# A change to a kernel

A Trainium2 kernel in raw Bass. Each change is traced through the code before it is run; then its result is given, and at the end why.

## The inputs

From the reference program:

~~~python
D_MODEL = 1024
BATCH = 1
SEQ = 1024
DEPTH = 1
DEC_BATCH = 8
DEC_SEQ = 8
PAST_LEN = 4096
PAGE_SIZE = 128
HEAD_DIM = 64
MIX_WIDTH = D_MODEL
RWKV_WIDTH = MIX_WIDTH // 2
ATTN_WIDTH = MIX_WIDTH - RWKV_WIDTH
RWKV_HEADS = RWKV_WIDTH // HEAD_DIM
ATTN_HEADS = ATTN_WIDTH // HEAD_DIM
DECAY_LORA = 32
AAA_LORA = 32
GATE_LORA = 96
RWKV_PROJ = 3 * RWKV_WIDTH + DECAY_LORA + AAA_LORA + GATE_LORA
IN_PROJ = RWKV_PROJ + 3 * ATTN_WIDTH
DILATED = ((128, 1), (512, 4), (2048, 16))
WIN_MAX = 2048
ROPE_THETA = 10000.0
N_GROUPS = 4
EXPERTS_PER_GROUP = 8
N_EXPERTS = N_GROUPS * EXPERTS_PER_GROUP
TOP_K_INNER = 2
EXPERT_FF = 256
PLE_DIM = 256
RMS_EPS = 1e-6
LNX_EPS = 1e-5 * HEAD_DIM
NEG_INF = -1e30
kernel_name = 'hymba_rwkv7_dilated_hmoe_step'
~~~

The reference program's inputs, by name, type and shape:

~~~text
x_prompt: float32 [1, 1024, 1024]
x_sample: float32 [8, 8, 1024]
cache_k_win: float32 [1, 8, 2048, 8, 64]
cache_v_win: float32 [1, 8, 2048, 8, 64]
state_wkv: float32 [1, 8, 8, 64, 64]
state_shift: float32 [1, 8, 1696]
p_prompt: float32 [1, 1, 1024, 256]
p_sample: float32 [1, 8, 8, 256]
norm_mix: float32 [1, 1024]
w_in: float32 [1, 1024, 3232]
mu_shift: float32 [1, 1696]
decay_w0: float32 [1, 512]
decay_w2: float32 [1, 32, 512]
iclr_a0: float32 [1, 512]
iclr_a2: float32 [1, 32, 512]
gate_g2: float32 [1, 96, 512]
k_k: float32 [1, 512]
k_a: float32 [1, 512]
r_k: float32 [1, 8, 64]
lnx_w: float32 [1, 512]
lnx_b: float32 [1, 512]
attn_out_norm: float32 [1, 512]
w_out: float32 [1, 1024, 1024]
norm_ffn: float32 [1, 1024]
router_group_w: float32 [1, 1024, 4]
router_group_b: float32 [1, 4]
router_expert_w: float32 [1, 1024, 32]
router_expert_b: float32 [1, 32]
expert_w_gate: float32 [1, 32, 1024, 256]
expert_w_up: float32 [1, 32, 1024, 256]
expert_w_down: float32 [1, 32, 256, 1024]
norm_ple: float32 [1, 1024]
ple_gate_w: float32 [1, 1024, 1024]
ple_proj: float32 [1, 256, 1024]
norm_final: float32 [1024]
~~~

## The kernel

This version passes the check below. Parts that the changes do not touch are left out, as marked.

~~~python
import numpy as np
import concourse.bass as bass
from concourse import mybir
from contextlib import ExitStack
D = 1024
KD = D // 128
S = 1024
NB, NT = 8, 8
TS = NB * NT
T = S + TS
CW = 64
NC = S // CW
# ... lines 13 to 19 left out
TT = 9
# ... lines 21 to 31 left out
for _n, _k in (("norm_mix", 8), ("mu_r", 4), ("mu_k", 4), ("mu_v", 4), ("mu_l", 2), ("w0", 4), ("a0", 4),
# ... lines 33 to 37 left out
def dyn(ap, i):
    return ap[:, bass.ds(i, 1)]
# ... lines 40 to 52 left out
def raw_out(act, bank, n, raw, rows=128):
# ... lines 54 to 60 left out
def inputs(nc, g):
    with ExitStack() as ctx:
        sb = lambda n, s: ctx.enter_context(nc.sbuf_tensor(n, s, f32))
        sem = g.sems["inputs"].__getitem__
        bank = g.bank
# ... lines 66 to 75 left out
        with nc.Block() as block:
            @block.sync
            def _(sp):
# ... lines 79 to 85 left out
                sp.dma_start(g.ones[:, :], g.d_ones).then_inc(params, 16)
# ... lines 87 to 89 left out
                sp.dma_start(g.edges[:, :, :], g.d_edges).then_inc(g.sems["early"]["edges"], 16)
                sp.dma_start(g.wwa0[:, :], g.d_w2a2[:, 0:128]).then_inc(g.sems["early"]["wwa_in0"], 16)
                for q, i in (("k", 1), ("r", 0), ("v", 2)):
                    sp.dma_start(g.w3[:, 1024 * i:1024 * i + 1024].rearrange("p (k c) -> p k c", k=KD), g.d_wrkv[0, i]).then_inc(g.sems["early"]["w3_" + q], 16)
# ... lines 94 to 100 left out
            def _(act):
# ... lines 102 to 110 left out
                def root(n):
                    a, w = CHUNKS[n]
                    act.wait_ge(meaned, n + 1)
                    act.activation(rstd[:, a:a + w], rstd[:, a:a + w], ACT.Sqrt).then_inc(rooted, 1)
# ... lines 115 to 139 left out
            def _(pe):
                def sums(n):
                    a, w = CHUNKS[n]
                    for k in range(KD):
                        m = KD * n + k
                        pe.wait_ge(squared, m + 1)
                        pe.matmul(bank[n][:, 0:w], g.ones[:, :], sq[:, m % 4, 0:w], start=(k == 0), stop=(k == KD - 1)).then_inc(summed, 1)
# ... lines 147 to 165 left out
                pe.wait_ge(g.sems["early"]["w3_k"], 16)
                pe.wait_ge(meaned, 3)
                for n, (a, w) in enumerate(CHUNKS):
                    for k in range(KD):
                        mm = pe.matmul(bank[n][:, 0:w], g.w3[:, 128 * (KD + k):128 * (KD + k) + 128], g.uT[:, k, a:a + w], start=(k == 0), stop=(k == KD - 1))
                    mm.then_inc(g.sems["early"]["k_mm"], 1)
            @block.vector
            def _(dve):
# ... lines 174 to 176 left out
                def norm(n):
                    a, w = CHUNKS[n]
                    dve.wait_ge(summed, KD * (n + 1))
                    dve.tensor_scalar(rstd[:, a:a + w], bank[n][:, 0:w], 1.0 / D, RMS_EPS, ALU.mult, ALU.add).then_inc(meaned, 1)
# ... lines 181 to 210 left out
                dve.wait_ge(g.sems["early"]["edges"], 16)
# ... lines 212 to 218 left out
def rwkv(nc, g):
    with ExitStack() as ctx:
        sb = lambda n, s: ctx.enter_context(nc.sbuf_tensor(n, s, f32))
        w3 = g.w3[:, :].rearrange("p (i k c) -> p i k c", i=3, k=KD)
        wqkv = g.w3[:, :].rearrange("p (k i c) -> p k i c", i=3, k=KD)
# ... lines 224 to 244 left out
        bank = g.bank
# ... lines 246 to 285 left out
        before = lambda j: j - 1 if j >= 1 else None
        after = lambda j: j + 1 if j + 1 < J else None
# ... lines 288 to 307 left out
        s = g.sems["rwkv"] | g.sems["early"]
# ... lines 309 to 314 left out
        with nc.Block() as block:
            @block.sync
            def _(sp):
                def load_w3(q, j):
                    sp.dma_start(w3[:, KIND[q], :, :], g.d_wrkv[j, KIND[q]]).then_inc(s["w3_" + q], 16)
# ... lines 320 to 334 left out
                for j in range(-1, J + 1):
# ... lines 336 to 362 left out
                    if jn == J - 1:
                        for q in "rkv":
                            sp.wait_ge(s[q + "_mm"], 3 * J)
                        sp.dma_start(g.w3[:, :], g.d_wqkv[0].rearrange("p k i c -> p (k i c)")).then_inc(g.qkv_in, 16)
# ... lines 367 to 373 left out
            def _(pe):
# ... lines 375 to 386 left out
                def project(q, n, p, out, rows):
                    a, w = CHUNKS[n]
                    for kd in rows:
                        mm = pe.matmul(out[:, 0:w], w3[:, KIND[q], kd, :], g.uT[:, kd, a:a + w], start=(kd == 0), stop=(kd == KD - 1))
# ... lines 391 to 522 left out
                def between(j):
                    jn, jp = after(j), before(j)
                    ahead, behind = jn is not None, jp is not None
# ... lines 526 to 537 left out
                    if ahead and j <= 0:
# ... lines 539 to 541 left out
                    for n in range(3):
                        if ahead and n:
# ... lines 544 to 546 left out
                    if behind and ahead or j == J - 1:
                        centers(jp)
                    for n in range(6):
                        if ahead and j >= 0 and n >= 2:
# ... lines 551 to 560 left out
                    for n in range(6):
                        if ahead:
# ... lines 563 to 567 left out
                        if ahead and n == 1:
# ... lines 569 to 572 left out
                        if ahead and n == 3:
# ... lines 574 to 578 left out
                    for n in range(4):
                        if ahead:
# ... lines 581 to 720 left out
            def _(act):
# ... lines 722 to 737 left out
                def between(j):
                    jn, jp = after(j), before(j)
                    ahead, behind, own = jn is not None, jp is not None, 0 <= j < J
                    def lora(n):
                        a, w = CHUNKS[n]
                        for q in "wa":
                            act.wait_ge(s[q + "_mm"], 3 * jn + n + 1)
                            act.activation((lw if q == "w" else icl)[:, a:a + w], bank[job_bank(j, q, n)][:, 0:w], ACT.Sigmoid,
                                           bias=param("w0" if q == "w" else "a0", jn)).then_inc(s[q + "_ev"], 1)
# ... lines 747 to 774 left out
                    if own and not ahead:
                        query_out()
                    if ahead:
# ... lines 778 to 780 left out
                    if ahead and jn:
# ... lines 782 to 784 left out
                    if ahead:
                        lora(1)
                        lora(2)
                    if own and ahead:
# ... lines 789 to 804 left out
                    if ahead and not jn:
# ... lines 806 to 808 left out
                    if ahead:
# ... lines 810 to 812 left out
                    if behind:
                        act.wait_ge(s["d_eps"], jp + 1)
                        act.activation(stat[:, :], stat[:, :], ACT.Sqrt).then_inc(s["d_root"], 1)
# ... lines 816 to 818 left out
                    if ahead:
# ... lines 820 to 827 left out
                    if ahead:
# ... lines 829 to 832 left out
                    if ahead:
                        act.wait_ge(s["a_max"], jn + 1)
                        act.activation(kstat[:, :], kstat[:, :], ACT.Sqrt).then_inc(s["a_root"], 1)
                    if own:
                        side(("turned", 1))
                    if ahead:
# ... lines 839 to 842 left out
                    if ahead:
# ... lines 844 to 848 left out
                    if ahead:
# ... lines 850 to 858 left out
                    if ahead:
# ... lines 860 to 865 left out
                    if ahead:
# ... lines 867 to 889 left out
            def _(dve):
# ... lines 891 to 927 left out
                def between(j):
                    jn, jp = after(j), before(j)
                    ahead, behind, own = jn is not None, jp is not None, 0 <= j < J
# ... lines 931 to 947 left out
                    if own:
# ... lines 949 to 957 left out
                        if ahead:
# ... lines 959 to 963 left out
                    if ahead and not own:
                        scan(jn, 0)
                    if ahead:
# ... lines 967 to 970 left out
                    if ahead:
# ... lines 972 to 980 left out
                    if ahead:
# ... lines 982 to 988 left out
                    if ahead:
# ... lines 990 to 1004 left out
                    if ahead:
# ... lines 1006 to 1011 left out
                    if ahead:
# ... lines 1013 to 1016 left out
                    if ahead:
# ... lines 1018 to 1025 left out
                    if ahead:
# ... lines 1027 to 1029 left out
                    if ahead:
# ... lines 1031 to 1126 left out
def attention(nc, g):
    with ExitStack() as ctx:
        sb = lambda n, s: ctx.enter_context(nc.sbuf_tensor(n, s, f32))
        bank = g.bank
# ... lines 1131 to 1134 left out
        w3 = g.w3[:, :].rearrange("p (k i c) -> p k i c", i=3, k=KD)
# ... lines 1136 to 1147 left out
        kc = g.cache[:, :].rearrange("p (b n) -> p b n", b=NB)
        vc = g.cache[:, :].rearrange("p (b k c) -> p b k c", b=NB, k=KB)
        s = g.sems["attention"]
# ... lines 1151 to 1155 left out
        TURNS = [(0, 4), (4, 4), (8, 3)]
# ... lines 1157 to 1178 left out
        with nc.Block() as block:
            @block.sync
            def _(sp):
                sp.dma_start(count[:, :], g.d_count).then_inc(s["count_in"], 16)
                sp.dma_start(g.cache[:, :], g.d_kcj[0]).then_inc(s["k_in"], 16)
                for j in range(J):
# ... lines 1185 to 1195 left out
                    sp.dma_start(g.cache[:, :], g.d_vcj[j]).then_inc(s["vc_in"], 16)
                    if j + 1 < J:
                        sp.wait_ge(s["v_mm"], 4 * j + 4)
                        sp.dma_start(w3[:, :, :, :], g.d_wqkv[j + 1]).then_inc(s["q_w"], 16)
# ... lines 1200 to 1202 left out
                    if j + 1 < J:
                        sp.wait_ge(s["d_valued"], j + 1)
                        sp.dma_start(g.cache[:, :], g.d_kcj[j + 1]).then_inc(s["k_in"], 16)
# ... lines 1206 to 1225 left out
            def _(pe):
                def project(j):
# ... lines 1228 to 1231 left out
                    for i in range(2 if j else 0):
                        for n, (a, w) in enumerate(CHUNKS):
                            if i and n:
                                pe.wait_ge(free[n - 1], uses(n - 1) * j)
                            for k in range(KD):
                                mm = pe.matmul(bank[QK[i][n]][:, 0:w], w3[:, k, i, :], g.uT[:, k, a:a + w], start=(k == 0), stop=(k == KD - 1))
# ... lines 1238 to 1243 left out
                def value_tiles(j, p, tiles):
                    t0, m, b = VJ[p]
                    for t in tiles:
                        rows = min(128, T - 128 * t)
                        for k in range(KD):
                            mm = pe.matmul(bank[b][0:rows, 128 * (t - t0):128 * (t - t0) + 128],
                                           g.uT[:, k, 128 * t:128 * t + rows], w3[:, k, 2, :], start=(k == 0), stop=(k == KD - 1))
# ... lines 1251 to 1579 left out
G, EPG, NE, FF = 4, 8, 32, 256
CAP = 128
# ... lines 1582 to 1586 left out
CAPS = [128] * 10 + [96] * 12 + [64] * 10
BASE = [sum(CAPS[:e]) for e in range(NE)]
SINGLES, PAIRED = CAPS.index(64), list(range(CAPS.index(64), NE, 2))
TURNS = [(e,) for e in range(SINGLES - 4 * len(PAIRED))]
for n, e in enumerate(PAIRED):
    TURNS += [(len(TURNS) - n + i,) for i in range(4)] + [(e, e + 1)]
NU = len(TURNS)
# ... lines 1594 to 1596 left out
rows_in = lambda u: sum(CAPS[e] for e in TURNS[u])
pairs_to = lambda u: sum(len(places) == 2 for places in TURNS[:u + 1])
gathers_to = lambda u: sum(len(TURNS[n]) for n in range(u % NX, u + 1, NX))
WSIZE = 2 * KD * FF + 2 * D
def rows_of(t):
    return min(128, T - 128 * t)
def split_weights(x):
    gate, up, down = x[:, 0:KD * FF], x[:, KD * FF:2 * KD * FF], x[:, 2 * KD * FF:WSIZE]
    cols = lambda v: v.rearrange("p (k f) -> p k f", k=KD)
    return cols(gate), cols(up), down.rearrange("p (f d) -> p f d", f=2)
# ... lines 1607 to 1611 left out
def load_chosen_up(sp, g, slot, e, loaded):
    wg, wu, _ = slot
    at = bass.ds(e, 1)
    sp.dma_start(wg, g.d_weg[at].rearrange("o (p k) f -> p (o k) f", p=128)).then_inc(loaded, 16)
    sp.dma_start(wu, g.d_weu[at].rearrange("o (p k) f -> p (o k) f", p=128)).then_inc(loaded, 16)
def load_chosen_down(sp, g, slot, e, loaded):
    sp.dma_start(slot[2], g.d_wed[bass.ds(e, 1)].rearrange("o (f p) d -> p (o f) d", p=128)).then_inc(loaded, 16)
def feed_forward(nc, g):
    with ExitStack() as ctx:
        sb = lambda n, s, d=f32: ctx.enter_context(nc.sbuf_tensor(n, s, d))
        bank = g.bank
        wo = g.wo
        w0, w1, w3 = g.w01[:, 0:WSIZE], g.w01[:, WSIZE:2 * WSIZE], sb("we3", [128, WSIZE])
        weights = [split_weights(x) for x in (w0, w1, g.cache[:, 0:WSIZE], w3[:, :])]
        gain, junk = w1[:, 0:D], w1[:, D:2 * D]
        wr = w1[:, 2 * D:2 * D + KD * WR].rearrange("p (k n) -> p k n", k=KD)
        pp = w3[:, 0:2 * D].rearrange("p (k n) -> p k n", k=2)
        pT = w3[:, 2 * D:2 * D + 2 * T].rearrange("p (k t) -> p k t", k=2)
        at = 2 * D + 2 * T
        iota, upper = w3[:, at:at + 128], w3[:, at + 128:at + 256]
        w4, w32, br = w3[:, at + 256:at + 256 + G], w3[:, at + 260:at + 260 + NE], w3[:, at + 292:at + 292 + G + NE]
        fixed, key = w3[:, at + 330:at + 330 + NE], w3[:, at + 362:at + 362 + NE]
        counted = w3[:, at + 1470:at + 1470 + NE]
        counts = w3[:, at + 1430:at + 1430 + NE]
        chosen = w3[:, at + 400:at + 400 + NE * NE].rearrange("p (r e) -> p r e", r=NE)
        xn = g.w3[:, :].rearrange("p (i d) -> p i d", i=3)
        xg = g.xg = [xn[:, i, :] for i in range(NX)]
        xnT = g.cache[:, 8 * D:10 * D].rearrange("p (i k q) -> p i k q", i=2, k=KD)
        xT = g.xT = [xnT[:, i, :, :] for i in range(2)]
        yo = g.yo = g.cache[:, 6 * D:8 * D].rearrange("p (i d) -> p i d", i=2)
        place = [g.cache[:, a:a + TT * 128].rearrange("p (t q) -> p t q", t=TT) for a in (8 * D, 6 * D)]
        gated = g.gated = sb("gated", [128, 2, 2, 2 * CAP])
        sg_rows = [gated[:, 0, i, :] for i in range(2)]
        sg_, hT = ([gated[:, a, i, :].rearrange("p (f q) -> p f q", f=2) for i in range(2)] for a in range(2))
        small = gated[:, :, :, :].rearrange("p a i q -> p (a i q)")
# ... lines 1647 to 1663 left out
        s = g.sems["feed_forward"]
# ... lines 1665 to 1667 left out
        with nc.Block() as block:
            @block.sync
            def _(sp):
# ... lines 1671 to 1687 left out
                for u in range(turn_of(IN_TURN[NE - NW - 1]) + 2):
                    for m in (load_of[e] + NW for e in TURNS[u]):
                        if m < NE:
                            which = sp.value_load(order[0:1, IN_TURN[m]:IN_TURN[m] + 1], min_val=0, max_val=NE - 1)
                            sp.wait_ge(s["up"], u + 1)
                            load_chosen_up(sp, g, weights[m % NW], which, w_in[m % NW])
                    for m in (load_of[e] + NW for e in TURNS[u - 1] if u):
                        if m < NE:
                            which = sp.value_load(order[0:1, IN_TURN[m]:IN_TURN[m] + 1], min_val=0, max_val=NE - 1)
                            sp.wait_ge(s["down"], u)
                            load_chosen_down(sp, g, weights[m % NW], which, wd_in[m % NW])
                sp.wait_ge(s["down"], turn_of(IN_TURN[NE - 4]) + 1)
                for k in range(KD):
                    if k == WSIZE // D:
                        sp.wait_ge(s["up"], turn_of(IN_TURN[NE - 3]) + 1)
                    sp.dma_start(g.wp[:, k, :], g.d_pgate[128 * k:128 * k + 128, :]).then_inc(g.wp_in[k], 16)
            @block.gpsimd
            def _(pool):
                pool.memset(g.h[64:128, TT - 1, :], 0.0).then_inc(s["zeroed"], 1)
                for i in range(3):
                    pool.wait_ge(kept[i], 16 * len(range(i, TT, 3)))
                pool.wait_ge(s["idx"], 1)
                for u, places in enumerate(TURNS):
                    if u == next(n for n, places in enumerate(TURNS) if max(places) >= NW):
                        pool.wait_ge(s["idx"], 2)
                    if u >= NX:
                        pool.wait_ge(s["x_turned"], u - NX + 1)
                    for i, e in enumerate(places):
# ... lines 1716 to 1721 stand in the diff
                    r = rows_of(t)
                    for part, rows in ((0, g.rwT), (1, g.attT)):
                        if t == TT - 1:
                            if t:
                                pe.wait_ge(s["evicted"], 4 * (t - 1) + 2 * part + 2)
                            for k in range(J):
                                for i in range(2):
                                    mm = pe.matmul(bank[2 * part][TS * i:TS * i + TS, :], rows[:, k, S:T], wo[:, J * part + k, 512 * i:512 * i + 512],
                                                   start=(k == 0), stop=(k == J - 1))
                            mm.then_inc(s["projected"], 2)
                            continue
                        for i in range(2):
                            if t:
                                pe.wait_ge(s["evicted"], 4 * (t - 1) + 2 * part + i + 1)
                            for k in range(J):
                                if t == 0 and i == 0:
                                    if part == 0:
                                        if k == 0:
                                            pe.wait_ge(g.rw_in, 16)
# ... lines 1741 to 1775 left out
                def rank():
                    pe.wait_ge(s["counted"], 1)
                    pe.matmul(bank[4][:, 0:TT * NE], upper, cnt, start=True, stop=False)
                    pe.matmul(bank[4][:, 0:TT * NE], g.ones[:, :], pre[:, 0:TT, :], start=False, stop=True)
                    pe.matmul(bank[5][:, 0:NE], g.ones[:, :], pre[:, TT, :], start=True, stop=True).then_inc(s["ranked"], 1)
# ... lines 1781 to 1786 left out
                def gather_turn(u):
                    n = rows_in(u)
                    pe.wait_ge(xg_in[u % NX], 16 * gathers_to(u))
                    if u >= 1:
                        pe.wait_ge(s["xev"], u)
# ... lines 1792 to 1794 left out
                    mm.then_inc(s["x_turned"], 1)
                def up(u):
                    pe.wait_ge(s["xev"], u + 1)
# ... lines 1798 to 1814 left out
                    mm.then_inc(s["up"], 1)
                def hidden_turn(u):
                    pe.wait_ge(s["gated"], pairs_to(u))
                    for f in range(2):
                        mm = pe.transpose(bank[6 + u % 2][:, 128 * f:128 * f + 128], sg_rows[u % 2][:, 128 * f:128 * f + 128], g.ident[:, :])
                    mm.then_inc(s["h_turned"], 1)
                def down(u):
# ... lines 1822 to 1824 left out
                    if u >= 2:
                        pe.wait_ge(s["yev"], u - 1)
# ... lines 1827 to 1833 left out
                    mm.then_inc(s["down"], 1)
                for t in range(TT):
                    r = rows_of(t)
                    mm = pe.matmul(bank[7][0:r, 128 + t:129 + t], g.sqsum[:, 128 * t:128 * t + r], g.ones[:, 0:1], start=True, stop=True)
# ... lines 1838 to 1863 left out
                for u in range(NU):
                    up(u)
                    if u + 1 < NU:
                        gather_turn(u + 1)
                    if u >= 1:
                        down(u - 1)
                    if len(TURNS[u]) == 2:
                        hidden_turn(u)
                down(NU - 1)
            @block.scalar
            def _(act):
                def embed_out(t):
                    r = rows_of(t)
                    act.wait_ge(s["p_done"], t + 1)
                    for i in range(2):
                        b = 2 * (t % 2)
                        made = bank[b + i][:, :] if t < TT - 1 else bank[b][TS * i:TS * i + TS, :]
                        last = act.activation(ple_p[0:r, t, 512 * i:512 * i + 512], made, ACT.Copy)
                    last.then_inc(s["p_out"], 1)
                def turned_out(t):
                    act.wait_ge(s["turned"], t + 1)
                    if t >= 2:
                        act.wait_ge(s["logits"], t - 1)
                    for i in range(2):
                        last = act.activation(xnT[:, t % 2, 4 * i:4 * i + 4, :].rearrange("p k q -> p (k q)"), bank[4 + i][:, :], ACT.Copy)
                    last.then_inc(s["evac"], 1)
                def result(u):
                    n, row = rows_in(u), BASE[TURNS[u][0]]
# ... lines 1892 to 1901 stand in the diff
                act.wait_ge(s["zeroed"], 1)
                for t in range(TT):
                    act.wait_ge(s["added"], t + 1)
                    act.activation(junk, g.h[:, t, :], ACT.Square, accum_out=g.ss[:, t:t + 1]).then_inc(s["squared"], 1)
                    act.wait_ge(s["f_meaned"], t + 1)
                    act.activation(ffn[:, t:t + 1], ffn[:, t:t + 1], ACT.Sqrt).then_inc(s["f_rooted"], 1)
                    if t >= 1:
                        turned_out(t - 1)
                embed_out(0)
                embed_out(1)
                turned_out(TT - 1)
                embed_out(2)
                embed_out(3)
                act.wait_ge(s["shifted"], 1)
                act.activation(eg, eg, ACT.Exp).then_inc(s["exped"], 1)
                embed_out(4)
                embed_out(5)
                act.wait_ge(s["shifted"], 2)
                act.activation(dl, dl, ACT.Exp).then_inc(s["exped"], 1)
                for t in range(6, TT):
                    embed_out(t)
                for u in range(NU):
                    act.wait_ge(s["up"], u + 1)
                    if u >= 2:
                        act.wait_ge(s["h"], u - 1)
                    if len(TURNS[u]) == 2:
                        act.activation(sg_rows[u % 2], bank[6 + u % 2][:, 0:256], ACT.Silu).then_inc(s["silu"], 1)
                    else:
                        n = rows_in(u)
                        act.activation(sg_[u % 2][:, :, 0:n], bank[6 + u % 2][:, 0:256].rearrange("p (f q) -> p f q", f=2)[:, :, 0:n], ACT.Silu).then_inc(s["silu"], 1)
                    if u >= 1:
                        result(u - 1)
                result(NU - 1)
                act.wait_ge(s["stored0"], 16 * -(-NU // 2))
                act.wait_ge(s["stored1"], 16 * (NU // 2))
            @block.vector
            def _(dve):
# ... lines 1939 to 1962 left out
                def normed(t):
                    x = ffn[:, t:t + 1]
                    dve.wait_ge(s["squared"], t + 1)
                    dve.tensor_scalar(x, g.ss[:, t:t + 1], 1.0 / D, RMS_EPS, ALU.mult, ALU.add).then_inc(s["f_meaned"], 1)
# ... lines 1967 to 2073 left out
                def first_rows(k):
# ... lines 2075 to 2083 left out
                    op(dve.tensor_copy(g.first_row[:, k, :], t2))
# ... lines 2085 to 2106 left out
                def gather_out(u):
                    n = rows_in(u)
                    dve.wait_ge(s["x_turned"], u + 1)
                    if u >= 2:
                        dve.wait_ge(s["up"], u - 1)
                    for c in range(2):
                        last = dve.tensor_copy(xT[u % 2][:, 4 * c:4 * c + 4, 0:n], bank[4 + c][:, :].rearrange("p (k q) -> p k q", k=4)[:, :, 0:n])
                    last.then_inc(s["xev"], 1)
                gather_out(0)
                ordered()
                gates()
                for u in range(NU):
                    n = rows_in(u)
                    if u + 1 < NU:
                        gather_out(u + 1)
                    dve.wait_ge(s["silu"], u + 1)
                    if len(TURNS[u]) == 2:
                        dve.tensor_tensor(sg_rows[u % 2], sg_rows[u % 2], bank[6 + u % 2][:, 256:512], ALU.mult).then_inc(s["gated"], 1)
                        dve.wait_ge(s["h_turned"], pairs_to(u))
                        if u >= 2:
                            dve.wait_ge(s["down"], u - 1)
                        dve.tensor_copy(hT[u % 2].rearrange("p f q -> p (f q)"), bank[6 + u % 2][:, 0:256]).then_inc(s["h"], 1)
                    else:
                        if u >= 2:
                            dve.wait_ge(s["down"], u - 1)
                        dve.tensor_tensor(hT[u % 2][:, :, 0:n], sg_[u % 2][:, :, 0:n],
                                          bank[6 + u % 2][:, 256:512].rearrange("p (f q) -> p f q", f=2)[:, :, 0:n], ALU.mult).then_inc(s["h"], 1)
                    if u in (1, 2):
# ... lines 2135 to 2140 stand in the diff
        bank = g.bank
        weights = [split_weights(x) for x in (g.cache[:, 0:WSIZE], sb("lw1", [128, WSIZE])[:, :])]
        idx, tok = sb("l_idx", [128, NE], i32), sb("l_tok", [128, TT], i32)
        xg, y = g.w3[:, 0:D], [g.w3[:, D * (i + 1):D * (i + 2)] for i in range(2)]
        yo, xT = g.cache[:, 6 * D:7 * D], g.cache[:, 7 * D:8 * D].rearrange("p (k q) -> p k q", k=KD)
        silu, hT = (g.cache[:, 8 * D + 256 * i:8 * D + 256 * i + 256].rearrange("p (f q) -> p f q", f=2) for i in range(2))
        now, here = g.now, sb("l_here", [128, 2, TT])
        weight, local, row = sb("l_weight", [128, 2, TT]), sb("l_local", [128, 2, TT]), sb("l_row", [128, 2, TT], i32)
        s = g.sems["later_passes"]
        most = nc.values_load(g.most[0:1, 0:1], min_val=0, max_val=T)
        def one_pass(p):
            with nc.Block() as block:
                @block.gpsimd
                def _(pool):
                    for n, semaphore in s.items():
                        if n not in ("scat", "x_in", "y0", "y1"):
                            pool.sem_clear(semaphore)
            with nc.Block() as block:
                @block.sync
# ... lines 2160 to 2165 left out
                def _(pool):
                    pool.wait_ge(s["tok_in"], 16)
                    pool.wait_ge(s["zero_in"], 16)
                    for k in range(2):
                        for t in range(TT):
                            pool.indirect_dma_start(g.table[:, :], bass.IndirectOffsetOnAxis(g.slot_a[:, k, t:t + 1], 0), tok[:, t:t + 1], None).then_inc(s["scat"], 16)
                    pool.wait_ge(s["scat"], p * (16 * 2 * TT))
            with nc.Block() as block:
                @block.sync
                def _(sp):
                    sp.dma_start(idx[:, :], g.table[0:SLOTS, :].rearrange("(p n) o -> p (n o)", p=128)[:, bass.ds(p * NE, NE)]).then_inc(s["idx_in"], 16)
                    for e in range(NE):
                        if e >= 2:
                            sp.wait_ge(s["down"], e - 1)
                        load_expert(sp, g, weights[e % 2], e, s[f"w{e % 2}"], s[f"w{e % 2}"])
                @block.gpsimd
                def _(pool):
                    pool.wait_ge(s["idx_in"], 16)
                    for e in range(NE):
                        if e:
                            pool.wait_ge(s["turned"], e)
                        pool.indirect_dma_start(xg, None, g.xn[:, :], bass.IndirectOffsetOnAxis(idx[:, e:e + 1], 0)).then_inc(s["x_in"], 16)
                @block.tensor
                def _(pe):
                    for e in range(NE):
                        pe.wait_ge(s["x_in"], p * (16 * NE) - 16 * (NE - e - 1))
                        if e:
                            pe.wait_ge(s["xev"], e)
# ... lines 2194 to 2197 left out
                        pe.wait_ge(s["xev"], e + 1)
# ... lines 2199 to 2205 left out
                        mm.then_inc(s["up"], 1)
                        pe.wait_ge(s["h"], e + 1)
                        if e:
                            pe.wait_ge(s["yev"], e)
# ... lines 2210 to 2212 left out
                        mm.then_inc(s["down"], 1)
                @block.scalar
                def _(act):
                    for e in range(NE):
                        act.wait_ge(s["up"], e + 1)
                        act.activation(silu[:, :, :].rearrange("p f q -> p (f q)"), bank[2][:, 0:256], ACT.Silu).then_inc(s["silu"], 1)
                        act.wait_ge(s["down"], e + 1)
                        if e:
                            act.wait_ge(s["stored"], 16 * e)
                        for c in range(2):
                            last = act.activation(yo[:, 512 * c:512 * c + 512], bank[4 + c][:, :], ACT.Copy)
                        last.then_inc(s["yev"], 1)
                        act.wait_ge(s["yev"], e + 1)
                        act.dma_start(g.yb2[e * CAP:(e + 1) * CAP, :], yo).then_inc(s["stored"], 16)
                    act.wait_ge(s["stored"], 16 * NE)
                @block.vector
                def _(dve):
                    for e in range(NE):
# ... lines 2231 to 2233 left out
                        last.then_inc(s["xev"], 1)
                        dve.wait_ge(s["silu"], e + 1)
                        dve.tensor_tensor(hT[:, :, :].rearrange("p f q -> p (f q)"), silu[:, :, :].rearrange("p f q -> p (f q)"),
                                          bank[2][:, 256:512], ALU.mult).then_inc(s["h"], 1)
            with nc.Block() as block:
                @block.vector
                def _(dve):
# ... lines 2241 to 2247 left out
                    for n in range(2 * TT):
                        t, k = n // 2, n % 2
                        dve.wait_ge(s[f"y{n % 2}"], p * (16 * TT) - 16 * (TT - n // 2 - 1))
                        dve.scalar_tensor_tensor(out=g.h[:, t, :], in0=y[n % 2], scalar=weight[:, k, t:t + 1], in1=g.h[:, t, :],
                                                 op0=ALU.mult, op1=ALU.add).then_inc(s["combined"], 1)
                        dve.drain()
                @block.gpsimd
                def _(pool):
                    pool.wait_ge(s["rows"], 1)
                    for n in range(2 * TT):
                        t, k = n // 2, n % 2
                        if n >= 2:
                            pool.wait_ge(s["combined"], n - 1)
                        pool.indirect_dma_start(y[n % 2], None, g.yb2[:, :], bass.IndirectOffsetOnAxis(row[:, k, t:t + 1], 0)).then_inc(s[f"y{n % 2}"], 16)
        with nc.If(most > 0):
            with nc.Fori(1, PASSES) as p:
                one_pass(p)
def finish(nc, g):
    with ExitStack() as ctx:
        sb = lambda n, s: ctx.enter_context(nc.sbuf_tensor(n, s, f32))
# ... lines 2268 to 2278 stand in the diff
        c = PC["norm_ple"]
        with nc.Block() as block:
            @block.sync
            def _(sp):
                sp.dma_start(fgain, g.d_final_gain).then_inc(gain_in, 16)
                for t in range(TT):
                    r = rows_of(t)
                    sp.wait_ge(y_ready, t + 1)
                    sp.dma_start(g.o_y[128 * t:128 * t + r, :], g.h[0:r, t, :]).then_inc(outs, 16)
# ... lines 2288 to 2297 stand in the diff
                def combine(t):
                    for k in range(2):
                        n = 2 * t + k
                        dve.wait_ge(y_in[n % 4], 16 * (n // 4 + 1))
                        dve.scalar_tensor_tensor(out=g.h[:, t, :], in0=y[n % 4], scalar=g.weight[:, k, t:t + 1], in1=g.h[:, t, :],
                                                 op0=ALU.mult, op1=ALU.add).then_inc(combined, 1)
                        dve.drain()
                def normalise(t):
                    x = rstd[:, t:t + 1]
                    dve.wait_ge(squared, t + 1)
                    dve.tensor_scalar(x, sq[:, t:t + 1], 1.0 / D, RMS_EPS, ALU.mult, ALU.add).then_inc(meaned, 1)
                    dve.wait_ge(rooted, t + 1)
                    dve.reciprocal(x, x)
                    dve.drain()
                    if t >= 2:
                        dve.wait_ge(turned, t - 1)
                    dve.tensor_scalar(un[:, t % 2, :], g.h[:, t, :], x, None, ALU.mult).then_inc(normed, 1)
                def turned_out(t):
                    dve.wait_ge(turned, t + 1)
# ... lines 2317 to 2327 left out
                for t in range(TT):
# ... lines 2329 to 2338 left out
                    dve.tensor_scalar(rout[0:r, t:t + 1], ss[0:r, t:t + 1], 1.0 / D, RMS_EPS, ALU.mult, ALU.add).then_inc(y_meaned, 1)
# ... lines 2340 to 2360 left out
                    if t < TT - 1:
                        for i in range(2):
                            for k in range(KD):
                                if t == 0 and i == 0:
                                    pe.wait_ge(g.wp_in[k], 16)
                                mm = pe.matmul(bank[4 + 2 * (t % 2) + i][:, :], uT[:, t % 2, k, :], wp[:, k, 512 * i:512 * i + 512], start=(k == 0), stop=(k == KD - 1))
                            if t == 0 and i == 0:
                                turn(1)
                    else:
                        for k in range(KD):
                            for i in range(2):
                                mm = pe.matmul(bank[4 + 2 * (t % 2)][TS * i:TS * i + TS, :], uT[:, t % 2, k, 0:TS], wp[:, k, 512 * i:512 * i + 512], start=(k == 0), stop=(k == KD - 1))
                    mm.then_inc(gates, 1)
                    if t + 2 < TT:
                        turn(t + 2)
            @block.scalar
            def _(act):
                def square(t):
                    act.wait_ge(combined, 2 * t + 2)
# ... lines 2380 to 2385 stand in the diff
                    r = rows_of(t)
                    if t + 2 < TT:
                        square(t + 2)
                    act.wait_ge(gates, t + 1)
                    if t >= 2:
                        act.wait_ge(updated, t - 1)
                    for i in range(2):
# ... lines 2393 to 2398 stand in the diff
                    act.activation(rout[0:r, t:t + 1], rout[0:r, t:t + 1], ACT.Sqrt).then_inc(y_rooted, 1)
CACHE_POSITIONS = [x for x in range(1536) if x % 16 < 8] + list(range(1536, 2048))
def masks():
    s, t = np.arange(CW)[:, None], np.arange(CW)[None, :]
    seq = (s // NT == t // NT)
    two = lambda m: np.concatenate([m, m], 0)
    low = np.stack([two(t < s), two((t < s) & seq)], 1)
    lev = lambda m: (s // (2 * m) == t // (2 * m)) & (s // m < t // m)
    level = np.stack([two(x) for x in (lev(1), lev(2), lev(4), lev(8), lev(16), lev(1).T, lev(32))], 1)
    pair = np.stack([two(np.concatenate([(s < t) & z, (s <= t) & z], 1)) for z in (np.ones_like(seq), seq)], 1)
    mseq = (np.arange(128)[:, None] % CW) // NT == np.arange(NB)[None, :]
    keep = np.ones(T)
    keep[np.arange(0, S, CW)] = 0
    keep[np.arange(S, T, NT)] = 0
    p, q = np.arange(128)[:, None], np.arange(128)[None, :]
    f = lambda m: np.ascontiguousarray(m.astype(np.float32))
    inv = np.power(np.float32(10000.0), -np.arange(32, dtype=np.float32) * np.float32(2.0) / np.float32(E)).astype(np.float32)
    pos = np.concatenate([np.arange(S), np.tile(4096 + np.arange(NT), NB)]).astype(np.float32)
    ang = (pos[None, :] * np.tile(inv, 4)[:, None]).astype(np.float32)
# ... lines 2418 to 2434 left out
    return dict(routing, mcache=f(mcache), mnew=f(mnew), own_tok=f(token[:, None] == own), own_half=f(own_half), cos=f(np.cos(ang)), sin=f(np.where(p % E < 32, 1, -1) * np.sin(ang)), count=f(count), m_low=f(low), m_level=f(level), m_pair=f(pair), m_seq=f(mseq), m_eye=f(two(s == t)),
                keep=f(np.broadcast_to(keep, (128, T))), ones=f(np.ones((128, 128))), headones=f(p // E == q // E), ident=f(p == q),
                center=f((p == q) - (p // E == q // E) / E), headsel=f(p // E == np.arange(2)[None, :]))
def lay_out(i):
    a = {k: np.asarray(v) for k, v in i.items()}
    x = np.concatenate([a["x_prompt"].reshape(S, D), a["x_sample"].reshape(TS, D)], 0)
# ... lines 2441 to 2447 left out
    for n, v in (("norm_mix", a["norm_mix"][0]), ("mu_r", mu[0:RW]), ("mu_k", mu[RW:2 * RW]), ("mu_v", mu[2 * RW:3 * RW]),
                 ("mu_l", mu[3 * RW:]), ("w0", a["decay_w0"][0]), ("a0", a["iclr_a0"][0]),
# ... lines 2450 to 2460 left out
    wr = np.pad(np.concatenate([a["router_group_w"][0], a["router_expert_w"][0]], 1), ((0, 0), (0, WR - G - NE)))
    return dict(masks(), kcj=kcj, wqkv=wqkv, wrkv=wrkv, x=x, wout=c(a["w_out"][0]), ffn_gain=over(a["norm_ffn"][0]), final_gain=over(a["norm_final"]),
                wr=c(wr.reshape(KD, 128, WR).transpose(1, 0, 2)), br=over(np.concatenate([a["router_group_b"][0], a["router_expert_b"][0]])),
                weg=c(a["expert_w_gate"][0]), weu=c(a["expert_w_up"][0]), wed=c(a["expert_w_down"][0]), pgate=c(a["ple_gate_w"][0]),
                pproj=c(a["ple_proj"][0]), pT=c(p.T), vcj=vcj, xT=c(x.T), prm=cols, win=c(np.pad(a["w_in"][0], ((0, 0), (0, 128)))),
                w2a2=c(np.concatenate([a["decay_w2"][0], a["iclr_a2"][0]], 0)), g2=c(a["gate_g2"][0]),
                edges=c(edges), stT=c(a["state_wkv"][0].transpose(1, 3, 0, 2).reshape(RW, NB * E)))
OUTS = dict(ends=(128, 3 * J + 2, 1 + NB), pwkv=(RW, E), swkv=(RW, NB * E), kT=(RW, T), v=(T, RW), y=(T, D))
NAMES = dict(
    early="s_const k_mm w3_r w3_k w3_v wwa_in0 edges",
    inputs="x0 x1 x2 x3 x4 x5 squared summed meaned rooted normed w_in done evac tail tail_evac first mixed mixed_b params",
    rwkv="wwa_in1 wg_in0 wg_in1 s0_in0 s0_in1 v_mm r_mm w_mm a_mm g_mm k_ev v_ev r_ev w_ev a_ev g_ev "
                 "ends a_cum a_kk a_sq a_ss a_max a_root a_rec a_nb a_nbx a_exp a_k a_bk a_v a_rkr a_ar1 a_query "
                 "b_am b_init b_slot b_free0 b_free1 b_z b_zev b_x b_xev b_t b_tev "
                 "c_u c_faded c_uev c_uev1 c_s c_sev c_y c_yev c_last c_um "
                 "d_in d_mean d_sq d_var d_eps d_root d_rec d_bc d_bcx ready t_mm t_ev",
    kept="qkv_in mixed_in rw_in turn_in c_outs rw_out out_ends wo0 wo1 wo2 wo3 wo4 wo5 wo6 wo7 wp0 wp1 wp2 wp3 wp4 wp5 wp6 wp7",
    attention="count_in tables q_w q_mm q_part q_turned k_turned exchanged q_done qd_done v_mm v_ev q_outs k_in vc_in zeroed "
                 "s_qk s_neg s_exp s_rt s_slot s_free0 s_free1 s_pv s_oev sq_done "
# ... lines 2480 to 2486 stand in the diff
class Parts:
    def __init__(self):
        self.sems, self.held = {}, {}
    def take(self, nc, stage):
        self.held[stage] = ExitStack()
        self.sems[stage] = {n: self.held[stage].enter_context(nc.semaphore(f"{stage}_{n}")) for n in NAMES[stage]}
    def give_back(self, *stages):
        for stage in stages:
            self.held.pop(stage).close()
    def clear(self, pool, *stages):
        for stage in stages:
            for semaphore in self.sems[stage].values():
                pool.sem_clear(semaphore)
def build(nc, g):
    with ExitStack() as ctx:
        sb = lambda n, s, d=f32: ctx.enter_context(nc.sbuf_tensor(n, s, d))
        g.bank = [ctx.enter_context(nc.psum_tensor(f"bank{i}", [128, 512], f32)) for i in range(8)]
        for stage in ("early", "kept", "inputs", "rwkv"):
            g.take(nc, stage)
        g.s_const = g.sems["early"]["s_const"]
        g.qkv_in, g.x_in, g.rw_in = (g.sems["kept"][n] for n in ("qkv_in", "mixed_in", "rw_in"))
        g.turn_in, g.c_outs, g.rw_out, g.out_ends = (g.sems["kept"][n] for n in ("turn_in", "c_outs", "rw_out", "out_ends"))
        g.wo_in, g.wp_in = ([g.sems["kept"][f"{n}{k}"] for k in range(KD)] for n in ("wo", "wp"))
# ... lines 2510 to 2514 left out
        g.ones, g.ident = sb("ones", [128, 128]), sb("ident", [128, 128])
        g.table = nc.dram_tensor("table", (SLOTS + 256, 1), i32, kind="Internal").ap()
        g.xn = nc.dram_tensor("xn_rows", (TT * 128, D), f32, kind="Internal").ap()
        g.rw = nc.dram_tensor("rw_rows", (RW, T), f32, kind="Internal").ap()
        g.yb = nc.dram_tensor("y_rows", (sum(CAPS), D), f32, kind="Internal").ap()
        g.yb2 = nc.dram_tensor("y_rows_later", (NE * CAP, D), f32, kind="Internal").ap()
        g.h = sb("h", [128, TT, D])
        g.ss = sb("ss", [128, TT])
        with ExitStack() as mix:
            sm = lambda n, s, d=f32: mix.enter_context(nc.sbuf_tensor(n, s, d))
            g.w3 = sm("w3", [128, 3 * KD * 128])
# ... lines 2526 to 2539 left out
                with nc.sbuf_tensor("tw", [64, T], f32) as g.tw, nc.sbuf_tensor("sg", [96, T], f32) as g.sg:
                    inputs(nc, g)
                    g.give_back("inputs")
                    g.take(nc, "attention")
                    rwkv(nc, g)
                    g.give_back("rwkv", "early")
            g.rwT, g.attT = (g.mixed[:, J * T * i:J * T * (i + 1)].rearrange("p (j t) -> p j t", j=J) for i in range(2))
            g.sqsum = g.mixed[:, 2 * J * T:(2 * J + 1) * T]
            g.ple_p = g.mixed[:, 0:TT * D].rearrange("p (t d) -> p t d", t=TT)
            g.spare = g.mixed[:, TT * D:(2 * J + 1) * T]
            g.cache = sm("cache", [128, NB * NSEL])
            g.wo = g.cache[:, 0:KD * D].rearrange("p (k d) -> p k d", k=KD)
            g.take(nc, "feed_forward")
            attention(nc, g)
            g.give_back("attention")
            g.gate = sm("gate_w", [128, 2, TT])
            g.slot_a, g.most = sm("slot_a", [128, 2, TT], i32), sm("most_i", [128, 1], i32)
            g.now = sm("now", [128, 1])
            g.row, g.turn = (g.spare[:, a:a + 2 * TT].rearrange("p (k t) -> p k t", k=2) for a in (538, 556))
# ... lines 2559 to 2564 stand in the diff
            later_passes(nc, g)
            finish(nc, g)
            g.give_back("feed_forward", "later_passes", "finish", "kept")
def kernel(**inputs):
    import concourse.bacc as bacc
    from concourse.bass_utils import run_bass_kernel_spmd as run
    nc = bacc.Bacc("TRN2", target_bir_lowering=False, num_devices=1)
    arrays = lay_out(inputs)
    g = Parts()
    for n, a in arrays.items():
        g.__dict__["d_" + n] = nc.dram_tensor("in_" + n, a.shape, mybir.dt.from_np(a.dtype), kind="ExternalInput").ap()
    for n, shape in OUTS.items():
        g.__dict__["o_" + n] = nc.dram_tensor("out_" + n, shape, f32, kind="ExternalOutput").ap()
    build(nc, g)
    r = run(nc, [{"in_" + n: a for n, a in arrays.items()}], core_ids=[0]).results[0]
    ends = np.asarray(r["out_ends"]).transpose(1, 0, 2).reshape(-1, 1 + NB)[:RP]
    y, kT, v = np.asarray(r["out_y"]), np.asarray(r["out_kT"]).T, np.asarray(r["out_v"])
    c = np.ascontiguousarray
    heads = lambda z, *lead: c(z).reshape(1, *lead, H, E)
    pwkv = np.asarray(r["out_pwkv"]).reshape(1, 1, H, E, E).transpose(0, 1, 2, 4, 3)
    swkv = np.asarray(r["out_swkv"]).reshape(H, E, NB, E).transpose(2, 0, 3, 1)[None]
    return (c(y[:S]).reshape(1, S, D), c(y[S:]).reshape(NB, NT, D), heads(kT[:S], 1, S), heads(v[:S], 1, S), c(pwkv),
            c(ends[:, 0].reshape(1, 1, RP)), heads(kT[S:], NB, NT), heads(v[S:], NB, NT), c(swkv),
            c(ends[:, 1:].T)[None])
~~~

## The check

Each version is built for the chip and then run in the instruction-level simulator with its race detector on. The run must end, and the outputs must be finite and agree with the reference within bounds. A version can fail by a data race, a semaphore race, a deadlock, NaN or inf, wrong values, a read of memory that it has not written, or a refusal by the build. The simulator fills memory that was never written with NaN and refuses most reads of bytes that still belong to an earlier tile.

## Change 1, to the kernel above

~~~diff
--- before.py
+++ after.py
@@ -1716,6 +1716,13 @@
                         pool.indirect_dma_start(xg[u % NX][64 * i:64 * i + CAPS[e], :], None, g.xn[:, :],
                                                 bass.IndirectOffsetOnAxis(idx[0:CAPS[e], e:e + 1], 0)).then_inc(xg_in[u % NX], 16)
                 g.clear(pool, "later_passes", "finish")
+                pool.wait_ge(s["h"], NU)
+                pool.wait_ge(s["down"], NU)
+                for n in range(2):
+                    pool.wait_ge(s[f"stored{n}"], 16 * len(range(n, NU, 2)))
+                for n in range(4):
+                    pool.indirect_dma_start(g.y_rows[n], None, g.yb[:, :], bass.IndirectOffsetOnAxis(g.first_row[:, n % 2, n // 2:n // 2 + 1], 0)).then_inc(
+                        g.sems["finish"][f"y{n}"], 16)
             @block.tensor
             def _(pe):
                 def project(t):
@@ -1892,10 +1899,12 @@
                     act.wait_ge(s["down"], u + 1)
                     if u >= 2:
                         act.wait_ge(s[f"stored{u % 2}"], 16 * (u // 2))
-                    for c in range(2):
+                    for c in range(2 if u < NU - 1 else 1):
                         last = act.activation(yo[0:n, u % 2, 512 * c:512 * c + 512], bank[2 * (u % 2) + c][0:n, :], ACT.Copy)
                     last.then_inc(s["yev"], 1)
                     act.wait_ge(s["yev"], u + 1)
+                    if u == NU - 1:
+                        act.wait_ge(s["last_half"], 1)
                     act.dma_start(g.yb[row:row + n, :], yo[0:n, u % 2, :]).then_inc(s[f"stored{u % 2}"], 16)
                 act.wait_ge(s["meaned"], 1)
                 act.activation(rstd, rstd, ACT.Sqrt).then_inc(s["rooted"], 1)
@@ -2135,6 +2144,10 @@
                         first_rows(u - 1)
                     if u in (3, 4):
                         later_rows(u - 3)
+                u, n = NU - 1, rows_in(NU - 1)
+                dve.wait_ge(s["down"], NU)
+                dve.wait_ge(s[f"stored{u % 2}"], 16 * (u // 2))
+                dve.tensor_copy(yo[0:n, u % 2, 512:1024], bank[2 * (u % 2) + 1][0:n, :]).then_inc(s["last_half"], 1)
 def later_passes(nc, g):
     with ExitStack() as ctx:
         sb = lambda n, s, d=f32: ctx.enter_context(nc.sbuf_tensor(n, s, d))
@@ -2268,11 +2281,12 @@
         sem = g.sems["finish"].__getitem__
         bank = g.bank
         wp = g.wp
-        y = [g.cache[:, i * D:i * D + D] for i in range(4)]
+        y = g.y_rows
         fgain, junk = g.cache[:, 4 * D:5 * D], g.cache[:, 5 * D:6 * D]
         un, sig = (g.cache[:, a * D:(a + 2) * D].rearrange("p (i d) -> p i d", i=2) for a in (6, 8))
         uT = sb("unT", [128, 2, KD, 128])
         rstd, ss, sq, rout = (sb(n, [128, TT]) for n in ("frstd", "fss", "fsq", "frout"))
+        ahead = sb("ahead", [128, 2])
         gain_in, combined, squared, meaned, rooted, normed, turned, evac, gates, sigd, updated, y_squared, y_meaned, y_rooted, y_ready, outs = (
             sem(n) for n in NAMES["finish"][:-4])
         y_in = [sem(f"y{i}") for i in range(4)]
@@ -2288,10 +2302,9 @@
                 sp.wait_ge(outs, 16 * TT)
             @block.gpsimd
             def _(pool):
-                for n in range(2 * TT):
+                for n in range(4, 2 * TT):
                     t, k = n // 2, n % 2
-                    if n >= 4:
-                        pool.wait_ge(combined, n - 3)
+                    pool.wait_ge(combined, n - 3)
                     pool.indirect_dma_start(y[n % 4], None, g.yb[:, :], bass.IndirectOffsetOnAxis(g.first_row[:, k, t:t + 1], 0)).then_inc(y_in[n % 4], 16)
             @block.vector
             def _(dve):
@@ -2380,6 +2393,9 @@
                     act.activation(junk, g.h[:, t, :], ACT.Square, accum_out=sq[:, t:t + 1]).then_inc(squared, 1)
                     act.wait_ge(meaned, t + 1)
                     act.activation(rstd[:, t:t + 1], rstd[:, t:t + 1], ACT.Sqrt).then_inc(rooted, 1)
+                def ahead_of_root(n):
+                    act.activation(ahead[:, n:n + 1], g.ones[:, 0:1], ACT.Sqrt)
+                ahead_of_root(0)
                 square(0)
                 square(1)
                 for t in range(TT):
@@ -2393,6 +2409,8 @@
                         gate = bank[4 + 2 * (t % 2) + i][:, :] if t < TT - 1 else bank[4 + 2 * (t % 2)][TS * i:TS * i + TS, :]
                         last = act.activation(sig[0:r, t % 2, 512 * i:512 * i + 512], gate, ACT.Sigmoid)
                     last.then_inc(sigd, 1)
+                    if t == TT - 1:
+                        ahead_of_root(1)
                     act.wait_ge(updated, t + 1)
                     act.activation(junk[0:r, :], g.h[0:r, t, :], ACT.Square, accum_out=ss[0:r, t:t + 1]).then_inc(y_squared, 1)
                     act.wait_ge(y_meaned, t + 1)
@@ -2480,7 +2498,7 @@
                  "d_scored d_read d_raised d_exped d_valued d_pick",
     feed_forward="summed meaned rooted gained projected evicted added zeroed squared f_meaned f_rooted consts xnorm turned evac logits lev "
                  "p_in shifted exped counted ranked placed found idx ordered p_done p_out "
-                 "x_turned xev up silu gated h_turned h down yev stored0 stored1 kept0 kept1 kept2 w0 w1 w2 w3 wd0 wd1 wd2 wd3 x0 x1 x2",
+                 "x_turned xev up silu gated h_turned h down yev last_half stored0 stored1 kept0 kept1 kept2 w0 w1 w2 w3 wd0 wd1 wd2 wd3 x0 x1 x2",
     later_passes="tok_in zero_in scat idx_in x_in turned xev up silu h down yev stored w0 w1 rows combined y0 y1",
     finish="gain_in combined squared meaned rooted normed turned evac gates sigd updated y_squared y_meaned y_rooted y_ready outs y0 y1 y2 y3")
 NAMES = {stage: names.split() for stage, names in NAMES.items()}
@@ -2559,6 +2577,7 @@
             g.weight, g.first_row = sm("weight", [128, 2, TT]), sm("first_row", [128, 2, TT], i32)
             g.w01 = sm("we01", [128, 2 * WSIZE])
             g.wp = g.w01[:, 0:KD * D].rearrange("p (k d) -> p k d", k=KD)
+            g.y_rows = [g.w01[:, (KD + i) * D:(KD + i + 1) * D] for i in range(4)]
             for stage in ("later_passes", "finish"):
                 g.take(nc, stage)
             feed_forward(nc, g)
~~~

### Trace

1. The diff in order, with no judgement yet.
 - Pool in `feed_forward`: waits on `h`, `down`, `stored0`, `stored1`, then four gathers from `g.yb` into `g.y_rows[n]`, incrementing finish `y0..y3`.
 - Act `result(u)`: the last turn copies only c=0 and waits for `last_half` before its store.
 - DVE: after its loop, copies the second half of the last turn from `bank[2*(u%2)+1]` to `yo`.
 - `finish`: `y` becomes `g.y_rows`. An `ahead` tensor [128,2] is added. Pool gathers start at n=4. Two extra Sqrt activations write `ahead`.
 - `NAMES`: `last_half` is added.
 - `build`: `g.y_rows` = `g.w01` columns 8D to 12D.

2. Constants. WSIZE = 2*8*256 + 2*1024 = 6144 = 6D, so `g.w01` is 12D wide. `w0` is 0..6D, `w1` is 6D..12D and `g.wp` is 0..8D. `y_rows` take 8D..9D, 9D..10D, 10D..11D and 11D..12D, ending exactly at the tensor's end. They miss `wp` and cover the up part (8D..10D) and down part (10D..12D) of slot 1. For turns, CAPS.index(64)=22 and PAIRED = 22, 24, 26, 28, 30. There are 22-20 = 2 leading singles, then five groups of four singles and a pair, so NU = 27. The last turn, u=26, is (30,31) with 128 rows.

3. Can the gathers overwrite slot 1 while it is in use? The last readers of `wu` and `down` in any slot are PE matmuls of `up(u)` and `down(u)`. `mm.then_inc(s["down"], 1)` fires once per turn, and `down(NU - 1)` is PE's last call. `pool.wait_ge(s["down"], NU)` waits for 27. The Trainium skill's TensorE page says matmuls complete in program order, so the 27th increment follows every weight read. Each weight load is a DMA that a turn consumes, so it landed before. The early tenants `gain` (6D..7D) and `junk` (7D..8D) lie below 8D. `wr` starts at 8D and serves the router before the turns, and slot 1's own expert load already replaces it. The SP loads of `wp[:, k]` end at 8D. No overlap remains.

4. Are the gather's indices written? `g.first_row` comes from `first_rows(k)`, called by DVE under `if u in (1, 2)` with k=0,1. Both precede the `h` increment of u=26. The two branches of the DVE loop each increment `h` once, so it reaches 27. `pool.wait_ge(s["h"], NU)` is therefore met only after the index writes on the FIFO VectorE. Indices: n=0,1,2,3 give (k,t) = (0,0),(1,0),(0,1),(1,1), the same as `t, k = n // 2, n % 2`. `first_row` is allocated before `feed_forward`, and `g.y_rows` is set before the call too.

5. Is all of `g.yb` stored? Even turns 0..26 number 14 and odd turns 13. Pool waits for 224 on `stored0` and 208 on `stored1`, the same totals as Act's final waits `-(-NU // 2)` = 14 and `NU // 2` = 13. The full multiples of 16 mean the data has landed. Two stores on one parity are never in flight together through `act.wait_ge(s[f"stored{u % 2}"], 16 * (u // 2))`. The later passes write `g.yb2`, not `g.yb`.

6. The split last turn: u=26, u%2=0, banks 0 and 1. Act waits `down` 27 and `stored0` 208, copies `bank[0]` into `yo[:,0,0:512]`, and increments `yev` to 27. DVE waits the same two values and copies `bank[1]` into `yo[:,0,512:1024]`. Could Act and DVE meet in one bank? They read banks 0 and 1, which the PSUM page treats as separate memories, and PE has no matmul left. DVE's overwrite of turn 24's half follows its store, the 13th on `stored0`, at 208. The store waits `yev` 27 and `last_half` 1, so both halves are written. For turn 25 the range is still 2, with banks 2 and 3 both copied by Act.

7. Can these waits form a cycle? PE's `down(26)` needs `yev` >= 25 and `h` 27. Act gives `yev` 25 after `result(24)`. DVE gives `h` 27 inside its loop, before its new waits. DVE's `stored0` 208 comes from `result(24)`, and Act needs `last_half` only for turn 26. Pool's new waits sit after all its expert gathers, which are its last work for others. No engine waits for Pool's new DMAs inside the block. The 14th increment of `stored0` cannot disturb DVE's wait for 208, because that store is issued after `last_half`.

8. Finish semaphores. `g.clear(pool, "later_passes", "finish")` stands before the new gathers on Pool's own queue, so the clear precedes their issue. `one_pass` clears only its own `s.items()`, and its `y0` and `y1` are the `later_passes` ones. In `finish`, DVE waits `16 * (n // 4 + 1)` = 16 for n=0..3. Pool's n=4 waits `combined` 1, then overwrites `y[0]` and lifts y0 to 32, after DVE has passed its wait at 16. At n=17 it waits 14, and combine 13 was the previous user of y[1]. The unconditional wait equals the old one for n >= 4.

9. Do the gathered rows survive the later passes? Their weights are `g.cache` and `lw1`, their `xg` and `y` are in `g.w3`, and `yo`, `xT`, `silu` and `hT` are in `g.cache`. None names `g.w01`. In `finish`, `fgain`, `junk`, `un` and `sig` are in `g.cache` from 4D up, and `uT` is a separate tensor.

10. The `ahead` activations read `g.ones[:, 0:1]`, a tensor of `build` loaded long before. They write columns 0 and 1, each once, and nothing reads them. SBUF to SBUF Sqrt of 1.0 is finite. The growth is 8 bytes per partition in `finish`, which lacks the 24 KiB `we3` that `feed_forward` held.

11. `last_half` starts where? `Parts.take` and `Parts.clear` both run over the names, so it is treated like its neighbours; the call that clears `feed_forward` is left out. `feed_forward` holds 54 semaphores, and with `kept` 23, `later_passes` 19 and `finish` 20 the total is 116, below the 256 on the core, of which some are reserved.

12. Weighing: the riskiest new access is the gather into 8D..12D of `g.w01` while the expert block still runs. `pool.wait_ge(s["down"], NU)` closes the overwrite, `h` closes the indices, and the two `stored` waits close the source. No fault is left in the printed lines, so the forecast is that the version will pass.

Verdict before the run: it passes the check (chance of passing: 89 in 100).

### Result

The version passed the check. It also gave the right result on a Trainium2 chip.

## Why change 1 passed

A near version failed with a semaphore race:

~~~text
SemaphoreRace: Activation (I-13826) waits for semaphore $207 feed_forward_yev >= 26, which can be met by Activation (I-13824) (incremented it to 26) and also by DVE (I-14598) (incremented it to 27): on hardware the wait may pass after either.
~~~

From that version to this one (the hunks that bear on the fault; 3 others are left out):

~~~diff
--- before.py
+++ after.py
@@ -1903,5 +1903,7 @@
                         last = act.activation(yo[0:n, u % 2, 512 * c:512 * c + 512], bank[2 * (u % 2) + c][0:n, :], ACT.Copy)
                     last.then_inc(s["yev"], 1)
-                    act.wait_ge(s["yev"], u + 1 if u < NU - 1 else NU + 1)
+                    act.wait_ge(s["yev"], u + 1)
+                    if u == NU - 1:
+                        act.wait_ge(s["last_half"], 1)
                     act.dma_start(g.yb[row:row + n, :], yo[0:n, u % 2, :]).then_inc(s[f"stored{u % 2}"], 16)
                 act.wait_ge(s["meaned"], 1)
@@ -2146,5 +2148,5 @@
                 dve.wait_ge(s["down"], NU)
                 dve.wait_ge(s[f"stored{u % 2}"], 16 * (u // 2))
-                dve.tensor_copy(yo[0:n, u % 2, 512:1024], bank[2 * (u % 2) + 1][0:n, :]).then_inc(s["yev"], 1)
+                dve.tensor_copy(yo[0:n, u % 2, 512:1024], bank[2 * (u % 2) + 1][0:n, :]).then_inc(s["last_half"], 1)
 def later_passes(nc, g):
     with ExitStack() as ctx:
@@ -2496,5 +2499,5 @@
     feed_forward="summed meaned rooted gained projected evicted added zeroed squared f_meaned f_rooted consts xnorm turned evac logits lev "
                  "p_in shifted exped counted ranked placed found idx ordered p_done p_out "
-                 "x_turned xev up silu gated h_turned h down yev stored0 stored1 kept0 kept1 kept2 w0 w1 w2 w3 wd0 wd1 wd2 wd3 x0 x1 x2",
+                 "x_turned xev up silu gated h_turned h down yev last_half stored0 stored1 kept0 kept1 kept2 w0 w1 w2 w3 wd0 wd1 wd2 wd3 x0 x1 x2",
     later_passes="tok_in zero_in scat idx_in x_in turned xev up silu h down yev stored w0 w1 rows combined y0 y1",
     finish="gain_in combined squared meaned rooted normed turned evac gates sigd updated y_squared y_meaned y_rooted y_ready outs y0 y1 y2 y3")
~~~

The delicate place is the last turn, u=26, whose row block two engines now copy. Act copies `bank[0]` and raises `yev`, DVE copies `bank[1]` and raises `last_half`, and the store is issued only after `act.wait_ge(s["yev"], u + 1)` and `act.wait_ge(s["last_half"], 1)`. Each semaphore has one incrementing engine, so each value has one meaning.

The near version let DVE's copy end in `.then_inc(s["yev"], 1)`. DVE is held there only by `down` 27 and `stored0` 208. The printed waits ask for `yev` 25 before `down(26)`, and the 208 comes from the store of turn 24. Neither is ordered after Act's wait for `yev` 26 in turn 25, or after the Act increment to 26 that this wait counts. The message says this: the wait for `>= 26` can be met by Activation (I-13824) or DVE (I-14598). If DVE came first, the store of turn 25 could start before Act's copy had finished; that outcome on a chip is not run.

The rule behind the message: an increment that a `>=` wait does not count, but that could also meet it in place of one that it counts, must be ordered after the wait or after the increments that the wait counts. The new gathers are held by `pool.wait_ge(s["down"], NU)`, `pool.wait_ge(s["h"], NU)` and the two `stored` waits.

The trace in hindsight. The forecast was right. Step 6 decided the split turn by showing that the store waits for both halves, and steps 3 to 5 closed the new gathers. The trace never stated why DVE needs a semaphore of its own: step 6 traces the waits without asking which engines may raise `yev`. Recounted: NU = 27, stores 14 and 13 (224 and 208), semaphores 54 + 23 + 19 + 20 = 116. Step 7 takes PE's wait for `h` from a left-out part of `down(u)`, step 10 takes the load of `g.ones` as finished long before, and step 11 leaves open the clearing of `feed_forward`. The pass shows no fault from these in the simulator, and the chip run gave the right result.

To carry over. When a copy is split between two engines and one consumer waits for both, check that the second engine's increment cannot also meet an earlier wait on the first engine's semaphore.
